# Layer with SSM, pooling and attention branches, gated merge and convolutional feed-forward

A Trainium2 kernel in Tile, and a series of changes to it. Each change is traced through the code, then its result is given.

The kernel takes 1152 tokens in three chunks of 384 columns and keeps features on the partitions. Phase one normalises the input, projects it through `w_in`, and runs the state-space, pooling and attention branches; later phases gate and merge them, apply the output projection and run a feed-forward network with a three-tap convolution. Each large product is three float32r matmuls over a high and a low part of both operands, accumulated in PSUM banks of tags `c` and `s`, four banks each. SBUF tiles come from tagged pools with fixed slot counts, and intermediates pass through DRAM tiles. The semaphores that order the engines and DMAs are derived from the order in which the code reads and writes each tile.

## The inputs

The reference program's inputs, by name, type and shape:

~~~text
x_prompt: float32 [1, 1024, 1024]
x_sample: float32 [8, 16, 1024]
mem_prompt: float32 [1, 256, 1024]
cache_mem_k: float32 [1, 8, 256, 4, 64]
cache_mem_v: float32 [1, 8, 256, 4, 64]
state_ssm_re: float32 [1, 8, 32, 64]
state_ssm_im: float32 [1, 8, 32, 64]
state_pool: float32 [1, 8, 15, 256]
state_conv: float32 [1, 8, 2, 2816]
g_pre1: float32 [1, 1024]
w_in: float32 [1, 1024, 1024]
ssm_lam_re: float32 [1, 32, 64]
ssm_lam_im: float32 [1, 32, 64]
ssm_log_dt: float32 [1, 32]
ssm_b_re: float32 [1, 32, 64, 16]
ssm_b_im: float32 [1, 32, 64, 16]
ssm_c_re: float32 [1, 32, 16, 64]
ssm_c_im: float32 [1, 32, 16, 64]
ssm_d: float32 [1, 512]
w_glu: float32 [1, 512, 512]
b_glu: float32 [1, 512]
w_pool: float32 [1, 4, 64, 64]
pool_scale: float32 [1, 256]
g_mem: float32 [1, 1024]
w_mem_k: float32 [1, 1024, 256]
w_mem_v: float32 [1, 1024, 256]
w_gate: float32 [1, 1024, 3072]
b_gate: float32 [1, 3072]
w_br_ssm: float32 [1, 512, 1024]
w_br_pool: float32 [1, 256, 1024]
w_br_mem: float32 [1, 256, 1024]
w_out: float32 [1, 1024, 1024]
g_post1: float32 [1, 1024]
g_pre2: float32 [1, 1024]
w_ffn_up: float32 [1, 1024, 5632]
w_dw: float32 [1, 3, 2816]
b_dw: float32 [1, 2816]
w_ffn_down: float32 [1, 2816, 1024]
g_post2: float32 [1, 1024]
~~~

## The kernel

This version passes the check below. Parts that the changes do not touch are left out, as marked.

~~~python
from contextlib import ExitStack
import concourse.bass as bass
import concourse.tile as tile
from concourse import mybir
from concourse.masks import make_identity
F32 = mybir.dt.float32
F32R = mybir.dt.float32r
I32 = mybir.dt.int32
AF = mybir.ActivationFunctionType
OP = mybir.AluOpType
AX = mybir.AxisListType
PSUM = bass.MemoryType.PSUM
DRAM = bass.MemoryType.DRAM
NT = 1152
NFF = 22
EPS = 1e-6
NSG = 6
V_GPRE1, V_GPRE2, V_GMEM, V_BGATE, V_BGLU = 0, 8, 16, 24, 48
V_PSCALE, V_D, V_WDW, V_BDW, V_GPOST1, V_GPOST2, V_N = 52, 54, 58, 124, 146, 154, 162
C_INV, C_INVW, C_E16, C_N = 0, 32, 34, 50
LOG2E = 1.4426950408889634
LN2_HI, LN2_LO = 0.693145751953125, 1.42860682030941723212e-6
INV2PI = 0.15915494309189535
PI2_1, PI2_2, PI2_3 = 6.28125, 1.93500518798828125e-3, 3.0199159819567e-7
RMAGIC = 12582912.0
class K:
    def __init__(self, tc, ctx, I, O, dbg=None):
        self.tc, self.nc, self.ctx, self.I, self.O = tc, tc.nc, ctx, I, O
        self.dbg = dbg or {}
        self.const = ctx.enter_context(tc.tile_pool(name="const", bufs=1))
        self.mp = ctx.enter_context(tc.tile_pool(name="m", bufs=9))
        self.raw = ctx.enter_context(tc.tile_pool(name="raw", bufs=3))
        self.w1 = ctx.enter_context(tc.tile_pool(name="w1", bufs=6))
        self.dram = ctx.enter_context(tc.tile_pool(name="dram", bufs=1, space=DRAM))
        self.ps = ctx.enter_context(tc.tile_pool(name="ps", bufs=4, space=PSUM))
    def pc(self):
        return self.ps.tile([128, 512], F32, tag="c", name="pc")
    def sm(self):
        return self.ps.tile([128, 512], F32, tag="s", name="ps")
    def mtile(self, shape, dt=F32, name="mt"):
        return self.mp.tile(shape, dt, tag="m", name=name)
    def rawtile(self, shape, name="rawt"):
        return self.raw.tile(shape, F32, tag="raw", name=name)
    def dump(self, name, ap):
        if name in self.dbg:
            self.nc.sync.dma_start(self.dbg[name], ap)
    def split(self, hi, lo, src, eng=None):
        nc = self.nc
        nc.scalar.activation(hi, src, AF.Copy)
        (eng or nc.vector).tensor_sub(lo, src, hi)
    def load_raw(self, src, shape=(128, 8, 128)):
        r = self.rawtile(list(shape))
        self.nc.sync.dma_start(r, src)
        return r
    def load_w(self, src, shape=(128, 8, 128), pool=None, tag="w", dst=None, r=None):
        pool = pool or self.w1
        if r is None:
            r = self.load_raw(src, shape)
        if dst is None:
            dst = [pool.tile(list(shape), F32R, tag=tag, name=n) for n in ("whi", "wlo")]
        self.split(dst[0], dst[1], r)
        return dst
    def rsqrt(self, pool, ss, n):
        nc = self.nc
        v = pool.tile([128, n], F32, tag="rs_v", name="rs_v", bufs=2)
        nc.vector.tensor_scalar(v, ss, 1.0 / 1024, EPS, op0=OP.mult, op1=OP.add)
        y = pool.tile([128, n], F32, tag="rs_y", name="rs_y", bufs=2)
        t = pool.tile([128, n], F32, tag="rs_t", name="rs_t", bufs=2)
        ti, yi = t.bitcast(I32), y.bitcast(I32)
        nc.vector.tensor_scalar(ti, v.bitcast(I32), 1, None, op0=OP.logical_shift_right)
        nc.vector.tensor_scalar(yi, ti, -1, 1597463007, op0=OP.mult, op1=OP.add)
        for _ in range(3):
            nc.vector.scalar_tensor_tensor(t, y, -0.5, y, op0=OP.mult, op1=OP.mult)
            nc.vector.tensor_mul(t, t, v)
            nc.vector.scalar_tensor_tensor(y, t, 1.5, y, op0=OP.add, op1=OP.mult)
        return y
    def row_bcast(self, pool, rs, n, bank=None):
        nc = self.nc
        d = pool.tile([128, n, 128], F32, tag="tmp", name="diag")
        nc.vector.tensor_mul(d, self.ident[:, None, :].to_broadcast([128, n, 128]),
                             rs[:, :, None].to_broadcast([128, n, 128]))
        b = (self.sm() if bank is None else bank)[:, 0:n * 128]
        nc.tensor.matmul(b, self.ones, d.rearrange("p t n -> p (t n)"), start=True, stop=True)
        return b
    def mm3(self, out, whi, wlo, xhi, xlo, start, stop):
        nc = self.nc
        nc.tensor.matmul(out, whi, xhi, start=start, stop=False)
        nc.tensor.matmul(out, whi, xlo, start=False, stop=False)
        nc.tensor.matmul(out, wlo, xhi, start=False, stop=stop)
    def consts(self):
        nc, c = self.nc, self.const
        self.vec = c.tile([128, V_N], F32, name="vec")
        nc.scalar.dma_start(self.vec, self.I["vec"])
        self.cst = c.tile([128, C_N], F32, name="cst")
        nc.scalar.dma_start(self.cst, self.I["cst"])
        self.ident = c.tile([128, 128], F32, name="ident")
        make_identity(nc, self.ident)
        self.ones = c.tile([128, 128], F32, name="ones")
        nc.gpsimd.memset(self.ones, 1.0)
    def feat_split(self, x, hi, lo, col, ks):
        nc = self.nc
        for k in ks:
            g = self.vec[:, col + k:col + k + 1]
            nc.scalar.activation(hi[:, k, :], x[:, k, :], AF.Copy, scale=g)
            nc.vector.scalar_tensor_tensor(lo[:, k, :], x[:, k, :], g, hi[:, k, :], op0=OP.mult, op1=OP.subtract)
    def feat_rms(self, P, x, n, engs):
        nc = self.nc
        ss = self.sm()[:, 0:n]
        for a in range(4):
            sq = P.tile([128, 2, n * 128], F32, tag="sq", name="sq")
            xa = x[:, 2 * a:2 * a + 2]
            if engs[a] is nc.scalar:
                nc.scalar.activation(sq, xa, AF.Square)
            else:
                engs[a].tensor_mul(sq, xa, xa)
            for k in range(2):
                for t in range(n):
                    nc.tensor.matmul(ss[:, t:t + 1], sq[:, k, t * 128:t * 128 + 128], self.ones[:, 0:1],
                                     start=(a, k, t) == (0, 0, 0), stop=(a, k, t) == (3, 1, n - 1))
        return self.rsqrt(P, ss, n)
    def h_load(self, c):
        x = self.mtile([128, 8, 384], F32, "xT")
        for a in range(4):
            self.nc.sync.dma_start(x[:, 2 * a:2 * a + 2], self.I["xT"][c][:, 2 * a:2 * a + 2])
        return x
    def h_split(self, x):
        hi = self.mtile([128, 8, 384], F32R, "hhi")
        lo = self.mtile([128, 8, 384], F32R, "hlo")
        self.hhi.append(hi)
        self.hlo.append(lo)
        self.feat_split(x, hi, lo, V_GPRE1, range(8))
    def h_rms(self, P, c, x, engs):
        rs = self.feat_rms(P, x, 3, engs)
        self.nc.scalar.activation(self.rb[:, c, :], self.row_bcast(P, rs, 3), AF.Copy)
    def proj(self, w, c, nk, xhi, xlo, wk=0, bank=None):
        whi, wlo = w
        b = (self.pc() if bank is None else bank)[:, 0:384]
        for kt in range(nk):
            self.mm3(b, whi[:, wk + kt, :], wlo[:, wk + kt, :], xhi(kt, c), xlo(kt, c), kt == 0, kt == nk - 1)
        return b
    def hx(self):
        return (lambda kt, c: self.hhi[c][:, kt, :]), (lambda kt, c: self.hlo[c][:, kt, :])
    @staticmethod
    def ch(c):
        return slice(c * 384, c * 384 + 384)
    def z_tile(self, w, c):
        return self.proj(w, c, 8, *self.hx())
    def scaled(self, P, c, b):
        sg = P.tile([128, 384], F32, tag="sg", name="sg")
        self.nc.vector.tensor_mul(sg, b, self.rb[:, c, :])
        return sg
    @staticmethod
    def pieces(c):
        return (((0, 2, 0, 144, 0), (2, 1, 0, 96, 288)),
                ((2, 1, 96, 144, 0), (3, 2, 0, 144, 48), (5, 1, 0, 48, 336)),
                ((5, 1, 48, 144, 0), (6, 2, 0, 144, 96)))[c]
    def mem_load(self):
        x = self.mtile([128, 8, 256], F32, "mem")
        for a in range(2):
            self.nc.sync.dma_start(x[:, 4 * a:4 * a + 4], self.I["memT"][:, 4 * a:4 * a + 4])
        return x
    def mem_prep(self, P, x):
        nc = self.nc
        mhi = self.mtile([128, 8, 256], F32R, "mhi")
        mlo = self.mtile([128, 8, 256], F32R, "mlo")
        self.feat_split(x, mhi, mlo, V_GMEM, range(8))
        rs = self.feat_rms(P, x, 2, [nc.gpsimd] * 4)
        rsm = P.tile([128, 2], F32, tag="rsm", name="rsm")
        nc.vector.tensor_copy(rsm, rs)
        rbs = P.tile([128, 256], F32, tag="find", name="rbs")
        nc.scalar.activation(rbs, self.row_bcast(P, rsm, 2), AF.Copy)
        return mhi, mlo, rsm, rbs
    def mem_kv(self, P, mem, nm, ws):
        nc = self.nc
        mhi, mlo, rs, rbs = mem
        kvs = P.tile([128, 2, 256], F32, tag="tmp", name="kvs")
        kv = [self.sm()[:, 0:256] for _ in range(2)]
        for h in range(2):
            whi, wlo = ws[h]
            for o in range(2):
                sl = slice(o * 128, o * 128 + 128)
                for k in range(4):
                    kt = 4 * h + k
                    if nm == "mk":
                        self.mm3(kv[o], whi[:, k, sl], wlo[:, k, sl], mhi[:, kt, :], mlo[:, kt, :], kt == 0, kt == 7)
                    else:
                        self.mm3(kv[o], mhi[:, kt, sl], mlo[:, kt, sl], whi[:, k, :], wlo[:, k, :], kt == 0, kt == 7)
        for o in range(2):
            if nm == "mk":
                nc.vector.tensor_mul(kvs[:, o, :], kv[o], rbs)
            else:
                nc.scalar.activation(kvs[:, o, :], kv[o], AF.Copy, scale=rs[:, o:o + 1])
        nc.sync.dma_start(self.O[nm], kvs)
    def start(self, P, pair, done):
        nc = self.nc
        self.hhi, self.hlo = [], []
        sh = (128, 4, 256)
        I = self.I
        V, G = nc.vector, nc.gpsimd
        x0 = self.h_load(0)
        rw = [self.load_raw(I["w_in"][m]) for m in pair]
        xm = self.mem_load()
        w = [self.load_w(None, r=rw[0])]
        self.h_split(x0)
        w.append(self.load_w(None, r=rw[1]))
        self.h_rms(P, 0, x0, (V, G, V, G))
        for i in range(2):
            done(pair[i], 0, self.z_tile(w[i], 0))
        x1 = self.h_load(1)
        wk = [self.load_w(I["w_mk"][h], sh) for h in range(2)]
        mem = self.mem_prep(P, xm)
        self.mem_kv(P, mem, "mk", wk)
        self.h_split(x1)
        self.h_rms(P, 1, x1, [G] * 4)
        for i in range(2):
            done(pair[i], 1, self.z_tile(w[i], 1))
        x2 = self.h_load(2)
        wv = [self.load_w(I["w_mv"][h], sh) for h in range(2)]
        self.mem_kv(P, mem, "mv", wv)
        self.h_split(x2)
        self.h_rms(P, 2, x2, [G] * 4)
        for i in range(2):
            done(pair[i], 2, self.z_tile(w[i], 2))
    def ssm_params(self, P):
        nc = self.nc
        V = nc.vector
        self.pp = pp = P
        par = pp.tile([128, 3, 16], F32, name="par", tag="par")
        nc.scalar.dma_start(par, self.I["lam"])
        lr, li = par[:, 0, :], par[:, 1, :]
        self.sm_n = 0
        def T(shape=(128, 16)):
            self.sm_n += 1
            return pp.tile(list(shape), F32, name=f"pr{self.sm_n}", tag=f"pr{self.sm_n}", bufs=1)
# ... lines 235 to 248 left out
        dt, mag, x = T(), T(), T()
        V.tensor_copy(x, par[:, 2, :])
        exp(dt, x)
        V.tensor_mul(x, lr, dt)
# ... lines 253 to 272 left out
        def cpow(dst, src, by):
            n = dst[1] - dst[0]
            d, s = slice(9 - dst[1], 9 - dst[0]), slice(9 - src[1], 9 - src[0])
            by = 8 - by
            br = PW[:, 0, by:by + 1, :].to_broadcast([128, n, 16])
            bi = PW[:, 1, by:by + 1, :].to_broadcast([128, n, 16])
            V.tensor_mul(t1[:, :n], PW[:, 0, s], br)
            V.tensor_mul(t2[:, :n], PW[:, 1, s], bi)
            V.tensor_sub(PW[:, 0, d], t1[:, :n], t2[:, :n])
            V.tensor_mul(t1[:, :n], PW[:, 0, s], bi)
            V.tensor_mul(t2[:, :n], PW[:, 1, s], br)
            V.tensor_add(PW[:, 1, d], t1[:, :n], t2[:, :n])
# ... lines 285 to 306 left out
        self.bc = bc = P.tile([128, 4, 16, 16], F32, tag="bc", name="bc")
        nc.sync.dma_start(bc, self.I["bc"])
        tm = P.tile([128, 576], F32, tag="tg", name="tm")[:, :512].rearrange("p (i b c) -> p i b c", i=2, b=16)
        G = nc.gpsimd
# ... lines 311 to 320 left out
        self.h0 = P.tile([128, 2, 16, 8], F32, tag="h0", name="h0")
        nc.sync.dma_start(self.h0, self.I["st"])
        self.fin = P.tile([128, 2, 16], F32, tag="fin", name="fin")
        self.find = P.tile([128, 2, 16, 8], F32, tag="find", name="find")
# ... lines 325 to 327 left out
    def ssm_table(self, P, q):
        V = self.nc.vector
        bq = slice(4 * q, 4 * q + 4)
        W = self.ar[2][:, 1024 * (q % 2):1024 * (q % 2) + 1024].rearrange("p (i b k) -> p i b k", i=2, b=4)
        for i in range(2):
            V.tensor_copy(W[:, i, :, 0], self.w8[i][:, bq])
        L = 1
        while L < 128:
            br = W[:, 0, :, L - 1:L].to_broadcast([128, 4, L])
            bi = W[:, 1, :, L - 1:L].to_broadcast([128, 4, L])
            a = P.tile([128, 256], F32, tag="tw", name="wa")[:, :4 * L].rearrange("p (b k) -> p b k", b=4)
            b = P.tile([128, 256], F32, tag="tw", name="wb")[:, :4 * L].rearrange("p (b k) -> p b k", b=4)
# ... lines 340 to 348 left out
    def ssm_prep(self, P, q):
        nc = self.nc
        G, V = nc.gpsimd, nc.vector
        bq = slice(4 * q, 4 * q + 4)
        PW = self.PW
        def pw(i, t0, n):
            return PW[:, i, t0:t0 + n, bq].rearrange("p t b -> p b t")[:, :, :, None].to_broadcast([128, 4, n, 16])
        def cf(a, n):
            return a[:, bq, None, :].to_broadcast([128, 4, n, 16])
        br, bi = cf(self.bb[:, 0], 8), cf(self.bb[:, 1], 8)
        BA = self.ar[2][:, 2048:3072].rearrange("p (i b t c) -> p i b t c", i=2, b=4, t=8)
        tm = P.tile([128, 576], F32, tag="tg", name="tg")[:, :512].rearrange("p (b t c) -> p b t c", b=4, t=8)
# ... lines 361 to 367 left out
        CA = P.tile([128, 2, 4, 9, 16], F32, tag="CA", name="CA")
        tm = P.tile([128, 576], F32, tag="tg", name="tg").rearrange("p (b t c) -> p b t c", b=4, t=9)
# ... lines 370 to 376 left out
        BAT = ar[:, 0:1024].rearrange("p (b i n) -> p b i n", b=4, i=2)
# ... lines 378 to 400 left out
        gs = P.tile([128, 128], F32, tag="gs", name="gs")
# ... lines 402 to 404 left out
        DG = self.DG[q]
        nc.sync.dma_start(DG[0:8].rearrange("s c (g d) -> (c g) s d", g=8), gs.rearrange("p (s c) -> p s c", s=8))
        Ts = P.tile([128, 8, 128], F32, tag="CA", name="Ts")
# ... lines 408 to 411 left out
    def ssm_main(self, P, q, D, prep):
        nc = self.nc
        G, V = nc.gpsimd, nc.vector
        BAT, Cs, Tq, W = prep
        U = P.tile([128, 8, 144], F32, tag="U", name="U")
# ... lines 417 to 429 left out
        def tmp(n=512, w=4):
            return P.tile([128, 576], F32, tag="tmp", name="tmp")[:, :n].rearrange("p (b k) -> p b k", b=w)
        Vt = P.tile([128, 2, 4, 128], F32, tag="V", name="V")
# ... lines 433 to 440 left out
        R = tmp()
# ... lines 442 to 444 left out
        Y = Vt
# ... lines 446 to 448 left out
        Xs = P.tile([128, 4, 2, 144], F32, tag="Xs", name="Xs")
# ... lines 450 to 462 left out
        sm = P.tile([128, 4, 4, 8], F32, tag="sd", name="sd")
# ... lines 464 to 479 left out
        Yo = P.tile([128, 8, 144], F32, tag="Yo", name="Yo")
# ... lines 481 to 489 left out
        DY = self.dram.tile([8, 16, 8, 144], F32, tag="DY", name="DY", bufs=4)
        nc.sync.dma_start(DY.rearrange("o c g k -> (o c) g k"), Yo)
        return DY
    def ssm_out(self, P):
        nc = self.nc
        nc.scalar.dma_start(self.O["ssm_p"], self.fin)
        nc.scalar.dma_start(self.O["ssm_s"], self.find)
    def pool_load(self, P, pb):
        nc = self.nc
        E = P.tile([128, 8, 162], F32, tag="U", name="E")
        nc.gpsimd.memset(E[:, :, 0:2], 0.0)
        sp = P.tile([128, 8, 8, 2], F32, tag="pst", name="pst")
        nc.sync.dma_start(sp, self.I["pst"][pb])
        D = self.Dz[4 + pb].rearrange("j p k -> p j k")
        nc.sync.dma_start(E[:, :, 2:130], D[:, :, 0:128])
        dz = P.tile([128, 8, 16], F32, tag="pst", name="dz")
# ... lines 506 to 512 left out
    def shift_add(self, out, x, s, rows=slice(0, 128)):
        V = self.nc.vector
        if s < 8:
            V.tensor_add(out[rows, s:8, :], x[rows, s:8, :], x[rows, 0:8 - s, :])
            V.tensor_add(out[rows, 0:s, 1:162], x[rows, 0:s, 1:162], x[rows, 8 - s:8, 0:161])
        else:
            V.tensor_add(out[rows, :, 1:162], x[rows, :, 1:162], x[rows, :, 0:161])
    def pool_branch(self, P, pb, E):
        nc = self.nc
        V, G = nc.vector, nc.gpsimd
        def grow(src, s, rows=slice(0, 128)):
            t = P.tile([128, 8, 162], F32, tag={2: "Xs", 4: "Yo"}.get(s, "U"), name=f"S{s}")
            G.memset(t[rows, :, 0:1], 0.0)
            self.shift_add(t, src, s, rows)
            return t
        diff = P.tile([128, 8, 144], F32, tag="Xs" if pb else "Yo", name="diff")
        def fin(S, rows):
            w = self.cst[rows, C_INVW + pb:C_INVW + pb + 1]
            tab = self.cst[rows, C_INV + 16 * pb:C_INV + 16 * pb + 16].rearrange("p (j k) -> p j k", j=8)
            V.tensor_mul(S[rows, :, 2:4], S[rows, :, 2:4], tab)
            V.tensor_sub(diff[rows, :, 0:2], S[rows, :, 2:4], E[rows, :, 2:4])
            V.scalar_tensor_tensor(diff[rows, :, 2:128], S[rows, :, 4:130], w, E[rows, :, 4:130], op0=OP.mult, op1=OP.subtract)
            for k in range(2):
                V.scalar_tensor_tensor(diff[rows, :, 128 + k:144:2], S[rows, :, 132 + k:162:4], w,
                                       E[rows, :, 132 + k:162:4], op0=OP.mult, op1=OP.subtract)
# ... lines 538 to 552 left out
        wp = P.tile([128, 128], F32, tag="gs", name="wp")
        nc.sync.dma_start(wp, self.I["w_pool"][pb])
        for c in range(3):
            b = self.sm()[:, 0:384]
            nc.tensor.matmul(b, wp, df[:, self.ch(c)], start=True, stop=True)
            yp = P.tile([128, 384], F32, tag="tmp", name="ypool")
            nc.scalar.activation(yp, b, AF.Copy, scale=self.vec[:, V_PSCALE + pb:V_PSCALE + pb + 1])
            nc.sync.dma_start(self.Dpool[pb][:, self.ch(c)], yp)
    def attention_decode(self, P):
        nc = self.nc
        cq = P.tile([128, 768], F32, tag="CA", name="cq")
# ... lines 564 to 574 left out
        for b in range(8):
            if b % 2 == 0:
                ck = P.tile([128, 2, 2, 256], F32, tag="U", name="ck")
# ... lines 578 to 583 left out
        mx = P.tile([128, 4], F32, tag="mxd", name="mx")
# ... lines 585 to 587 left out
        rs = P.tile([128, 4], F32, tag="rsum", name="rsum")
        p = P.tile([128, 4, 256], F32, tag="bc", name="pd")
# ... lines 590 to 594 left out
        PT = P.tile([128, 4, 2, 128], F32, tag="V", name="PT")
# ... lines 596 to 603 left out
        for b in range(8):
            if b % 2 == 0:
                cv = P.tile([128, 2, 2, 256], F32, tag="U", name="cv")
# ... lines 607 to 611 left out
        ot = P.tile([128, 2, 8, 16], F32, tag="tmp", name="otd")
# ... lines 613 to 620 left out
    def attention(self, P, pools):
# ... lines 622 to 630 left out
        r = P.tile([128, 2, 256], F32, tag="tmp", name="kr")
        nc.sync.dma_start(r, self.O["mk"])
        self.split(Kh, Kl, r)
        for hp in range(2):
            r = P.tile([128, 8, 128], F32, tag="U", name="qr")
            nc.sync.dma_start(r, self.Dq[hp].rearrange("p (j k) -> p j k", j=8)[:, :, 0:128])
            self.split(Qh[:, hp], Ql[:, hp], r)
        r = P.tile([128, 2, 2, 2, 64], F32, tag="tmp", name="vr")
# ... lines 639 to 643 left out
        sel = P.tile([4, 4, 128], F32R, tag="tg", name="sel")
        nc.vector.tensor_copy(sel, self.ident[0:4, 0:4, None].to_broadcast([4, 4, 128]))
        mx = P.tile([128, 8, 2, 2], F32, tag="mx", name="mx")
# ... lines 647 to 664 left out
        for g in range(2):
            gs = slice(4 * g, 4 * g + 4)
            for hp in range(2):
                yt = P.tile([128, 4, 128], F32, tag="tmp", name="yt")
                yf = yt.rearrange("p j k -> p (j k)")
                for e in range(2):
# ... lines 671 to 682 left out
                    for m in range(2):
                        nc.tensor.matmul(o, va[:, m, 2 * hp + e, :], pT[:, m, :], start=m == 0, stop=m == 1)
                    nc.vector.reciprocal(yf[es], o[zs])
                    nc.vector.tensor_mul(yf[es], o[es], yf[es])
# ... lines 687 to 690 left out
    def phase1(self):
        nc, tc = self.nc, self.tc
        D = self.dram
        self.Dmem = D.tile([2, 128, NT], F32, name="Dmem")
        self.Dpool = D.tile([2, 128, NT], F32, name="Dpool")
        self.Dz = [D.tile([8, 128, 144], F32, name=f"Dz{m}") for m in range(6)]
        self.DG = [D.tile([16, 16, 128], F32, name=f"DG{q}") for q in range(4)]
        self.Dq = D.tile([2, 128, NT], F32, name="Dq")
        self.Dsg = D.tile([8 + NSG, 3, 128, 384], F32, name="Dsg")
        self.rbs = ExitStack()
        self.rb = self.rbs.enter_context(tc.tile_pool(name="rb", bufs=1)).tile([128, 3, 384], F32, name="rb")
        with ExitStack() as ctx:
            def pool(name, bufs):
                return ctx.enter_context(tc.tile_pool(name=name, bufs=bufs))
            P = _Multi(pool("p1", 1), {"U": pool("p1u", 2), "tmp": pool("p1m", 2), "sg": pool("p1s", 3),
                                       "tw": pool("p1w", 2), "pst": pool("p1t", 2)})
            P.alias = {"sq": "U"}
            def done(m, c, b):
                sg = self.scaled(P, c, b)
                if m >= 6:
                    nc.sync.dma_start(self.Dq[m - 6][:, self.ch(c)], sg)
                    return
                for j, n, k0, k1, col in self.pieces(c):
                    nc.sync.dma_start(self.Dz[m][j:j + n, :, k0:k1].rearrange("j p k -> p j k"),
                                      sg[:, col:col + n * (k1 - k0)].rearrange("p (j k) -> p j k", j=n))
            def z(m):
                w = self.load_w(self.I["w_in"][m])
                for c in range(3):
                    done(m, c, self.z_tile(w, c))
            zero = P.tile([128, 128], F32, tag="gs", name="zero")
            nc.gpsimd.memset(zero, 0.0)
            for q in range(4):
                nc.scalar.dma_start(self.DG[q][8:16].rearrange("s c n -> (s c) n"), zero)
            self.pout = P.tile([128, 2, 8, 18], F32, tag="pout", name="pout")
            self.start(P, (0, 1), done)
            self.ssm_params(P)
            for m in (2, 3, 6, 7, 4, 5):
                z(m)
            self.DY = []
            prep = [self.ssm_prep(P, q) for q in range(2)]
            for q in range(4):
                self.DY.append(self.ssm_main(P, q, self.Dz[q], prep[q]))
                if q < 2:
                    prep.append(self.ssm_prep(P, q + 2))
            self.ssm_out(P)
            def pools(pb):
                self.pool_branch(P, pb, self.pool_load(P, pb))
            self.attention(P, [lambda: pools(0), lambda: pools(1)])
            nc.sync.dma_start(self.O["pool"], self.pout)
            for f in range(8 + NSG):
                m = 8 + f if f < 8 else f - 8
                with tc.high_priority():
                    gw = self.load_w(self.I["w_gate"][m])
                for c in range(3):
                    b = self.proj(gw, c, 8, *self.hx())
                    with tc.high_priority():
                        nc.sync.dma_start(self.Dsg[f, c], self.gate(P, m, b, c))
    def gate(self, P, m, b, c):
        sg = self.scaled(P, c, b)
        self.nc.scalar.activation(sg, sg, AF.Sigmoid, bias=self.vec[:, V_BGATE + m:V_BGATE + m + 1])
        return sg
    def load_gate(self, P, f, c):
        sg = P.tile([128, 384], F32, tag="pl", name="sgl")
        self.nc.sync.dma_start(sg, self.Dsg[f, c])
        return sg
    def load_op(self, P, D, nk, c, ssm=False):
        op = []
        for k in range(nk):
            r = self.rawtile([128, 384], "br")
            if ssm:
                for j, n, k0, k1, col in self.pieces(c):
                    for i in range(n):
                        self.nc.sync.dma_start(r[:, col + 144 * i:col + 144 * i + k1 - k0],
                                               D[k][7 - j - i, :, :, k0:k1].rearrange("c g k -> (c g) k"))
            else:
                self.nc.sync.dma_start(r, D[k][:, self.ch(c)])
            op.append(self.split_op(P, r))
        return op
    def split_op(self, P, r):
        t = [P.tile([128, 384], F32R, tag="op", name=n) for n in ("ohi", "olo")]
        self.split(t[0], t[1], r)
        return t
    @staticmethod
    def opx(op):
        return (lambda kt, c: op[c][kt][0]), (lambda kt, c: op[c][kt][1])
    def glu(self, P, w, c):
# ... lines 777 to 779 left out
        for o in range(4):
            b = self.proj(w[o // 2], c, 4, lambda kt, c: y[kt][0], lambda kt, c: y[kt][1], wk=4 * (o % 2))
            sg = P.tile([128, 384], F32, tag="sg", name="sg")
            nc.scalar.activation(sg, b, AF.Sigmoid, bias=self.vec[:, V_BGLU + o:V_BGLU + o + 1])
            ys = P.tile([128, 384], F32, tag="pl", name="ys")
# ... lines 785 to 787 left out
        return out
    def branch(self, P, gw, bw, nk, wk, g, f, c, x):
        if gw is None:
            sg = self.load_gate(P, 8 + f, c)
        else:
            sg = self.gate(P, 8 * g + f, self.proj(gw, c, 8, *self.hx()), c)
        b = self.proj(bw, c, nk, *x, wk=wk, bank=self.sm())
        m = self.merged[c][:, f, :]
        if g == 2:
            self.nc.vector.tensor_mul(m, b, sg)
        else:
            self.nc.vector.tensor_mul(sg, b, sg)
            self.nc.gpsimd.tensor_add(m, m, sg)
    def phase_g(self):
        nc, tc = self.nc, self.tc
        with ExitStack() as ctx:
            def pool(name, bufs):
                return ctx.enter_context(tc.tile_pool(name=name, bufs=bufs, reuse_waits="tile"))
            P = _Multi(pool("gp", 1), {"op": pool("gop", 30), "sg": pool("gsg", 4), "pl": pool("gpl", 3)})
# ... lines 807 to 834 left out
    def phase_o(self):
        nc, tc = self.nc, self.tc
        V, G = nc.vector, nc.gpsimd
        self.Dx2 = self.dram.tile([3, 8, 128, 384], F32, name="Dx2")
        self.h2hi, self.h2lo = [], []
        with ExitStack() as ctx:
            def pool(name, bufs):
                return ctx.enter_context(tc.tile_pool(name=name, bufs=bufs, reuse_waits="tile"))
            P = _Multi(pool("o", 1), {"wm": pool("owm", 6), "sq": pool("osq", 2), "ssa": pool("oss", 2), "x": pool("ox", 4)})
# ... lines 844 to 853 left out
            def sumsq(f, src, ss):
                if f == 0:
                    nc.scalar.activation(ss, src, AF.Square)
                else:
                    sq = P.tile([128, 384], F32, tag="sq", name="sq")
                    nc.scalar.activation(sq, src, AF.Square)
                    G.tensor_add(ss, ss, sq)
            def rms_row(ss):
                s3 = self.sm()[:, 0:3]
                for t in range(3):
                    nc.tensor.matmul(s3[:, t:t + 1], ss[:, t * 128:t * 128 + 128], self.ones[:, 0:1], start=True, stop=True)
                return self.row_bcast(P, self.rsqrt(P, s3, 3), 3)
            for c in range(3):
                oT = self.merged[c]
                ss = P.tile([128, 384], F32, tag="ssa", name="ssa")
                for f in range(8):
                    b = self.proj(ws[f], c, 8, lambda kt, c: mh[c][0][:, kt, :], lambda kt, c: mh[c][1][:, kt, :])
                    nc.scalar.activation(oT[:, f, :], b, AF.Copy)
                    sumsq(f, b, ss)
                rb = rms_row(ss)
                ss2 = P.tile([128, 384], F32, tag="ssa", name="ss2")
                for f in range(8):
                    if f % 2 == 0:
                        x = P.tile([128, 2, 384], F32, tag="x", name="x")
                        nc.sync.dma_start(x, self.I["xT"][c][:, f:f + 2])
                    V.scalar_tensor_tensor(oT[:, f, :], oT[:, f, :], self.vec[:, V_GPOST1 + f:V_GPOST1 + f + 1], rb,
                                           op0=OP.mult, op1=OP.mult)
                    V.tensor_add(oT[:, f, :], oT[:, f, :], x[:, f % 2, :])
                    if f % 2:
                        nc.sync.dma_start(self.Dx2[c, f - 1:f + 1].rearrange("f p n -> p f n"), oT[:, f - 1:f + 1])
                    sumsq(f, oT[:, f, :], ss2)
                rb = rms_row(ss2)
                hi = self.mtile([128, 8, 384], F32R, "h2hi")
                lo = self.mtile([128, 8, 384], F32R, "h2lo")
                self.h2hi.append(hi)
                self.h2lo.append(lo)
                for f in range(8):
                    V.scalar_tensor_tensor(oT[:, f, :], oT[:, f, :], self.vec[:, V_GPRE2 + f:V_GPRE2 + f + 1], rb,
                                           op0=OP.mult, op1=OP.mult)
                    self.split(hi[:, f, :], lo[:, f, :], oT[:, f, :])
    def phase_f(self):
        nc, tc = self.nc, self.tc
        V, G = nc.vector, nc.gpsimd
        self.yacc = [self.mtile([128, 8, 384], F32, f"yacc{c}") for c in range(3)]
        hx = (lambda kt, c: self.h2hi[c][:, kt, :]), (lambda kt, c: self.h2lo[c][:, kt, :])
        with ExitStack() as ctx:
            def pool(name, bufs):
                return ctx.enter_context(tc.tile_pool(name=name, bufs=bufs, reuse_waits="tile"))
            P = _Multi(pool("f", 1), {"ax": pool("fa", 2), "act": pool("fact", 4), "cv": pool("fcv", 2)})
            P.alias = {"sq": "ax", "tmp": "fin"}
            cst = P.tile([128, NFF, 2, 8], F32, tag="cst", name="cstate")
            nc.sync.dma_start(cst, self.I["cstate"])
            stash = P.tile([128, NFF, 2, 17], F32, tag="stash", name="stash")
            class S:
                pass
            def begin(ff):
                s = S()
                s.ff = ff
                s.aw = self.load_w(self.I["w_up"][ff])
                s.gw = self.load_w(self.I["w_up"][NFF + ff])
                s.dw = None
                s.ax = P.tile([128, 10, 144], F32, tag="ax", name="ax")
                s.t = P.tile([128, NT], F32, tag="cv", name="cv")
                s.hi = None
                s.g = {}
                return s
            def wd(s, k):
                return self.vec[:, V_WDW + k * NFF + s.ff:V_WDW + k * NFF + s.ff + 1]
            def up_a(s, c):
                ab = self.proj(s.aw, c, 8, *hx)
                axf = s.ax.rearrange("p j k -> p (j k)")
                nc.scalar.activation(axf[:, 288 + c * 384:672 + c * 384], ab, AF.Copy)
                nc.scalar.activation(s.t[:, self.ch(c)], ab, AF.Identity, scale=wd(s, 2),
                                     bias=self.vec[:, V_BDW + s.ff:V_BDW + s.ff + 1])
            def conv(s):
                ax, t = s.ax, s.t
                axf = ax.rearrange("p j k -> p (j k)")
                G.tensor_copy(ax[:, 0:2, 1:144], ax[:, 8:10, 0:143])
                G.memset(ax[:, 0:2, 0:1], 0.0)
                G.tensor_copy(ax[:, 0:2, 128:144:2], cst[:, s.ff])
                G.tensor_copy(stash[:, s.ff], ax[:, 8:10, 127:144])
                V.scalar_tensor_tensor(t, axf[:, 0:1152], wd(s, 0), t, op0=OP.mult, op1=OP.add)
                V.scalar_tensor_tensor(t, axf[:, 144:1296], wd(s, 1), t, op0=OP.mult, op1=OP.add)
                nc.scalar.activation(t, t, AF.Gelu_apprx_tanh)
                s.dw = self.load_w(self.I["w_down"][s.ff], (128, 1024), pool=self.w2)
            def up_g(s, c):
                s.g[c] = self.proj(s.gw, c, 8, *hx)
            def act(s, c):
                if s.hi is None:
                    s.hi = P.tile([128, NT], F32R, tag="act", name="ahi")
                    s.lo = P.tile([128, NT], F32R, tag="act", name="alo")
                t, ch = s.t, self.ch(c)
                V.tensor_mul(t[:, ch], t[:, ch], s.g[c])
                self.split(s.hi[:, ch], s.lo[:, ch], t[:, ch])
            def down(ss, c, f):
                b = self.sm()[:, 0:384]
                fs = slice(f * 128, f * 128 + 128)
                for i, s in enumerate(ss):
                    self.mm3(b, s.dw[0][:, fs], s.dw[1][:, fs], s.hi[:, self.ch(c)], s.lo[:, self.ch(c)],
                             i == 0, i == len(ss) - 1)
                dst = self.yacc[c][:, f, :]
                if ss[0].ff == 0:
                    nc.scalar.activation(dst, b, AF.Copy)
                else:
                    V.tensor_add(dst, dst, b)
            def final_sum(c, last):
                y = self.yacc[c]
                sa = {}
                sb = P.tile([128, 2, 384], F32, tag="stash", name="ssf")
                for f in range(8):
                    down(last, c, f)
                    i = 0
                    if i not in sa:
                        sa[i] = sb[:, i]
                        nc.scalar.activation(sa[i], y[:, f, :], AF.Square)
                        continue
                    sq = P.tile([128, 384], F32, tag="sq", name="sq")
                    nc.scalar.activation(sq, y[:, f, :], AF.Square)
                    with tc.high_priority():
                        (V if i else G).tensor_add(sa[i], sa[i], sq)
                ss = sums[c] = self.sm()[:, 0:3]
                for i in sa:
                    for t in range(3):
                        nc.tensor.matmul(ss[:, t:t + 1], sa[i][:, t * 128:t * 128 + 128], self.ones[:, 0:1],
                                         start=(i, t) == (0, 0), stop=(i, t) == (len(sa) - 1, 2))
            def final_out(c):
                y = self.yacc[c]
                with tc.high_priority():
                    rb = self.row_bcast(P, self.rsqrt(P, sums[c], 3), 3, self.pc())
                order = tc.keep_in_program_order if c == 2 else lambda i: i
                add = None
                for f in range(8):
                    if f % 2 == 0:
                        if c < 2:
                            x2 = self.w1.tile([128, 2, 384], F32, tag="w", name="x2r")
                        elif f < 6:
                            x2 = self.rawtile([128, 2, 384], "x2r")
                        else:
                            x2 = P.tile([128, 2, 384], F32, tag="cv", name="x2r")
                        nc.sync.dma_start(x2, self.Dx2[c, f:f + 2].rearrange("f p n -> p f n"))
                    order(V.scalar_tensor_tensor(y[:, f, :], y[:, f, :], self.vec[:, V_GPOST2 + f:V_GPOST2 + f + 1], rb,
                                                 op0=OP.mult, op1=OP.mult))
                    if f % 2 == 0:
                        add = lambda f=f, x2=x2: order(V.tensor_add(y[:, f, :], y[:, f, :], x2[:, 0, :]))
                    else:
                        add()
                        G.tensor_add(y[:, f, :], y[:, f, :], x2[:, 1, :])
                    if c == 2 and f % 2:
                        nc.sync.dma_start(self.O["y"][c, f - 1], y[:, f - 1])
                        nc.sync.dma_start(self.O["y"][c, f], y[:, f])
                    elif f % 2:
                        nc.sync.dma_start(self.O["y"][c, f - 1:f + 1].rearrange("f p n -> p f n"), y[:, f - 1:f + 1])
            sums = {}
            s0, s1 = begin(0), begin(1)
            for c in range(2):
# ... lines 1009 to 1043 left out
            def gate(c):
                for s in last:
                    up_g(s, c)
                    act(s, c)
# ... lines 1048 to 1055 left out
class _Multi:
    def __init__(self, base, by_tag):
        self.base, self.by, self.alias = base, by_tag, {}
    def tile(self, shape, dt, tag=None, name=None, bufs=None):
        tag = self.alias.get(tag, tag)
        p = self.by.get(tag, self.base)
        kw = {"bufs": bufs} if bufs else {}
        return p.tile(shape, dt, tag=tag, name=name, **kw)
def emit(tc, I, O, dbg=None, stop=99):
    with ExitStack() as ctx:
# ... lines 1066 to 1075 left out
        with tc.tile_pool(name="w2", bufs=4, reuse_waits="tile") as w2:
# ... lines 1077 to 1081 left out
def _rows():
    import numpy as np
    r = np.zeros((8, 144), np.int64)
    for j in range(8):
        r[j, :128] = 8 * np.arange(128) + j
        k = np.arange(16)
        r[j, 128:] = 1024 + (k // 2) * 16 + 8 * (k % 2) + j
    return r.ravel()
# ... lines 1090 to 1100 left out
    def cols(v):
        return v.reshape(-1, 128).T
# ... lines 1103 to 1116 left out
    def wt(w):
        kk, m = w.shape
        return c(w.reshape(kk // 128, 128, m // 128, 128).transpose(2, 1, 0, 3))
    def grp(w, n):
        m = w.shape[0]
        return c(w.reshape(m // n, n, *w.shape[1:]).transpose(0, 2, 1, 3, 4).reshape(m // n, 128, n * w.shape[2], 128))
# ... lines 1123 to 1139 left out
    def gn(v):
        v = v.reshape(16, 128, *v.shape[2:])
        return v.swapaxes(0, 1)
# ... lines 1143 to 1157 left out
_OUT = {"y": (3, 8, 128, 384), "mk": (128, 2, 256), "mv": (128, 2, 256), "ssm_p": (128, 2, 16),
# ... lines 1159 to 1166 left out
    def ung(v):
        v = v.swapaxes(0, 1)
        return v.reshape(32, 64, *v.shape[2:])
# ... lines 1170 to 1180 left out
def kernel(**inputs):
    import concourse.bacc as bacc
    from concourse.bass_utils import run_bass_kernel_spmd
    nc = bacc.Bacc("TRN2", target_bir_lowering=False, num_devices=1)
    arrays = _layout(inputs)
    I = {n: nc.dram_tensor(f"in_{n}", a.shape, mybir.dt.from_np(a.dtype), kind="ExternalInput").ap()
         for n, a in arrays.items()}
    O = {n: nc.dram_tensor(f"out_{n}", s, F32, kind="ExternalOutput").ap() for n, s in _OUT.items()}
    with tile.TileContext(nc, schedule_with_timeline_sim=True) as tc:
        emit(tc, I, O)
    r = run_bass_kernel_spmd(nc, [{f"in_{n}": a for n, a in arrays.items()}], core_ids=[0])
    return _unlayout({n: r.results[0][f"out_{n}"] for n in _OUT})
~~~

## The check

Each version is built for the chip and then run in the instruction-level simulator with its race detector on. The run must end, and the outputs must be finite and agree with the reference within bounds. A version can fail by a data race (a PSUM bank conflict among them), a semaphore race, a deadlock, NaN or inf, wrong values, a read of memory that it has not written, or a refusal by the build. The simulator fills memory that was never written with NaN and refuses most reads of bytes that still belong to an earlier tile. Tile gives a tile its slot at its first write; tiles of one tag take their slots in the order in which the code first writes them, while other ready work may be reordered; a deadlock over slots is found when the kernel is built.

## Change 1, to the kernel above

~~~diff
--- before.py
+++ after.py
@@ -900,7 +900,7 @@
             def pool(name, bufs):
                 return ctx.enter_context(tc.tile_pool(name=name, bufs=bufs, reuse_waits="tile"))
             P = _Multi(pool("f", 1), {"ax": pool("fa", 2), "act": pool("fact", 4), "cv": pool("fcv", 2)})
-            P.alias = {"sq": "ax", "tmp": "fin"}
+            P.alias = {"sq": "ax", "tmp": "cst", "act2": "ax"}
             cst = P.tile([128, NFF, 2, 8], F32, tag="cst", name="cstate")
             nc.sync.dma_start(cst, self.I["cstate"])
             stash = P.tile([128, NFF, 2, 17], F32, tag="stash", name="stash")
@@ -958,13 +958,13 @@
                     V.tensor_add(dst, dst, b)
             def final_sum(c, last):
                 y = self.yacc[c]
+                ss = sums[c] = self.sm()[:, 0:3]
                 sa = {}
-                sb = P.tile([128, 2, 384], F32, tag="stash", name="ssf")
                 for f in range(8):
                     down(last, c, f)
-                    i = 0
+                    i = f % 2 if c == 2 else 0
                     if i not in sa:
-                        sa[i] = sb[:, i]
+                        sa[i] = P.tile([128, 384], F32, tag="act2", name="ssf")
                         nc.scalar.activation(sa[i], y[:, f, :], AF.Square)
                         continue
                     sq = P.tile([128, 384], F32, tag="sq", name="sq")
~~~

In `final_sum` the change first-names `ss` ahead of the loop, keeps two partial sums when `c == 2`, draws them through `act2` as `ax`, and aliases `tmp` to `cst`. Two things are to be checked: whether the tile `cst` has had its last read when `diag` needs its slot, and whether the two `ax` slots cover `sa[0]`, `sa[1]` and `sq` at `c == 2`.

`row_bcast` takes `d` from `tag="tmp"`, now `cst`: one slot of pool `f`, which must hold 352 floats per partition for `cstate` and 384 for `diag`. `cst` is read by `G.tensor_copy(ax[:, 0:2, 128:144:2], cst[:, s.ff])` in `conv`. `diag` depends on `sums[c]`, which depends on `y`, and `y` accumulates every `ff` through the `s.hi` that follows its `conv`. All those reads lie upstream of `diag`, so this slot comes free.

Pool `fa` gives `ax` two slots. At `c == 2`, `f = 0` writes `sa[0]` and `f = 1` writes `sa[1]`, both in `ax`, and both are last read by the matmuls behind the loop. At `f = 2` the tile `sq`, also `ax`, asks for a third slot.

`sa[0]` is freed after matmuls that follow the adds of `f = 2, 4, 6`, and the first of these reads this very `sq`. `sa[1]` is freed after the adds of `f = 3, 5, 7`, whose `sq` tiles are first written later. Neither slot can come free before `sq` is written, and `sq` cannot be written without one.

Verdict: it deadlocks.

Result: the version deadlocked.

~~~text
DeadlockException: Deadlock detected!
Tile sq_14458 (needed by I-14459, InstActivation from kernel.py::971) is waiting for a slot of tag 'ax' of pool 'fa' (bufs=2); all of that tag's slots are held by ssf_14438, ssf_14448.
If the tiles on a line above must be live at the same time, raise bufs= for their tag or give some of them another tag.
  line 1189, in kernel: with tile.TileContext(nc, schedule_with_timeline_sim=True) as tc:
~~~

## Change 2, to the kernel above

~~~diff
--- before.py
+++ after.py
@@ -900,7 +900,7 @@
             def pool(name, bufs):
                 return ctx.enter_context(tc.tile_pool(name=name, bufs=bufs, reuse_waits="tile"))
             P = _Multi(pool("f", 1), {"ax": pool("fa", 2), "act": pool("fact", 4), "cv": pool("fcv", 2)})
-            P.alias = {"sq": "ax", "tmp": "fin"}
+            P.alias = {"sq": "ax", "tmp": "cst"}
             cst = P.tile([128, NFF, 2, 8], F32, tag="cst", name="cstate")
             nc.sync.dma_start(cst, self.I["cstate"])
             stash = P.tile([128, NFF, 2, 17], F32, tag="stash", name="stash")
@@ -956,26 +956,25 @@
                     nc.scalar.activation(dst, b, AF.Copy)
                 else:
                     V.tensor_add(dst, dst, b)
-            def final_sum(c, last):
+            def final_sum(c, last, fs=range(8)):
                 y = self.yacc[c]
-                sa = {}
-                sb = P.tile([128, 2, 384], F32, tag="stash", name="ssf")
-                for f in range(8):
+                if c not in sums:
+                    sums[c] = self.sm()[:, 0:3]
+                ss = sums[c]
+                for f in fs:
                     down(last, c, f)
-                    i = 0
-                    if i not in sa:
-                        sa[i] = sb[:, i]
-                        nc.scalar.activation(sa[i], y[:, f, :], AF.Square)
-                        continue
-                    sq = P.tile([128, 384], F32, tag="sq", name="sq")
-                    nc.scalar.activation(sq, y[:, f, :], AF.Square)
-                    with tc.high_priority():
-                        (V if i else G).tensor_add(sa[i], sa[i], sq)
-                ss = sums[c] = self.sm()[:, 0:3]
-                for i in sa:
+                    if f % 2 == 0:
+                        sq = P.tile([128, 2, 384], F32, tag="sq", name="sq")
+                    nc.scalar.activation(sq[:, f % 2], y[:, f, :], AF.Square)
+                    k = f % 2
+                    if c < 2:
+                        if f % 2 == 0:
+                            continue
+                        G.tensor_add(sq[:, 0], sq[:, 0], sq[:, 1])
+                        k = 0
                     for t in range(3):
-                        nc.tensor.matmul(ss[:, t:t + 1], sa[i][:, t * 128:t * 128 + 128], self.ones[:, 0:1],
-                                         start=(i, t) == (0, 0), stop=(i, t) == (len(sa) - 1, 2))
+                        nc.tensor.matmul(ss[:, t:t + 1], sq[:, k, t * 128:t * 128 + 128], self.ones[:, 0:1],
+                                         start=t == 0 and f == (1 if c < 2 else 0), stop=(f, t) == (7, 2))
             def final_out(c):
                 y = self.yacc[c]
                 with tc.high_priority():
~~~

The change makes `final_sum` add each square, or each summed pair, into `ss` by matmuls inside the `f` loop, and aliases `tmp` to `cst`. Two things are to be checked: whether the one `start` per chunk makes all three columns of `ss` begin afresh and then accumulate, and whether `ss`, held across the `down` calls, leaves them enough banks of tag `s`.

The first matmul into each `ss` has `t == 0` and `f` equal to 1 for `c < 2` or 0 for `c == 2`; it alone carries `start`. `sm()` hands out `[128, 512]` fp32, one whole 2 KiB bank, and the 128 columns of `sq` make the output span all four quadrants. The Trainium skill's page "PSUM — Partial Sum Buffer" states that such a matmul clears the bank's written-bits there, and that later ones overwrite where a bit is clear and add where it is set. Columns 1 and 2 therefore begin by overwriting, and 12 matmuls, or 24 at `c == 2`, sum all eight `f`.

Tag `s` has four banks. An `ss` is held from its first matmul until `rsqrt` reads it, so three chunks hold at most three. `down` needs one, which `V.tensor_add(dst, dst, b)` frees without waiting for later code, and `final_out` broadcasts through `self.pc()`. One bank always remains.

`diag`, now in the slot of `cst`, depends on `y`, which accumulates every `ff` after its `conv` has read `cst`. Each `sq` is last read within its own pair of `f`, so the two `ax` slots come free in turn.

Verdict: it passes the check.

Result: the version passed the check.

## Change 3, to the kernel above

~~~diff
--- before.py
+++ after.py
@@ -958,20 +958,18 @@
                     V.tensor_add(dst, dst, b)
             def final_sum(c, last):
                 y = self.yacc[c]
+                ss = sums[c] = self.sm()[:, 0:3]
                 sa = {}
-                sb = P.tile([128, 2, 384], F32, tag="stash", name="ssf")
                 for f in range(8):
                     down(last, c, f)
-                    i = 0
+                    i = f % 2 if c == 2 else 0
                     if i not in sa:
-                        sa[i] = sb[:, i]
+                        sa[i] = P.tile([128, 384], F32, tag="act2", name="ssf")
                         nc.scalar.activation(sa[i], y[:, f, :], AF.Square)
                         continue
                     sq = P.tile([128, 384], F32, tag="sq", name="sq")
                     nc.scalar.activation(sq, y[:, f, :], AF.Square)
-                    with tc.high_priority():
-                        (V if i else G).tensor_add(sa[i], sa[i], sq)
-                ss = sums[c] = self.sm()[:, 0:3]
+                    (V if i else G).tensor_add(sa[i], sa[i], sq)
                 for i in sa:
                     for t in range(3):
                         nc.tensor.matmul(ss[:, t:t + 1], sa[i][:, t * 128:t * 128 + 128], self.ones[:, 0:1],
~~~

The change replaces `sb` in `final_sum` by tiles of tag `act2`, two when `c == 2`, names `ss` before the loop, and drops the high priority of the adds. Two things are to be checked: whether the `start` and `stop` flags make one group per column of `ss` over all of `sa`, and whether tag `act2` has a slot for every `sa` tile live at once.

At `c == 2` the loop over `sa` issues 2 × 3 = 6 matmuls; `start` stands on `(0, 0)` and `stop` on `(1, 2)`. That `start` clears the written-bits of the whole bank of `ss`, so columns 1 and 2 overwrite at `i = 0`, and all three columns add at `i = 1`. The flags are right. Naming `ss` early takes no bank, since its first write is still behind the loop.

`P.alias` has no entry for `act2`, so the tag falls to the base pool `f` with `bufs` 1. At `c == 2`, `f = 0` writes `sa[0]` into that slot, and `sa[1]` at `f = 1` must wait until the matmuls behind the loop have read `sa[0]`.

Those matmuls need the adds of `f = 2, 4, 6`. Tag `sq` is `ax`, two slots. The `sq` of `f = 2` and `f = 4` are added and freed; those of `f = 3` and `f = 5` stay, because their adds need `sa[1]`. Both slots are now held and the `sq` of `f = 6` has none. `sa[0]` waits for that `sq`, that `sq` for `sa[1]`, and `sa[1]` for `sa[0]`: a deadlock.

Verdict: it deadlocks.

Result: the version deadlocked.

~~~text
DeadlockException: Deadlock detected!
Tile ssf_14446 (needed by I-14447, InstActivation from kernel.py::968) is waiting for a slot of tag 'act2' of pool 'f' (bufs=1); all of that tag's slots are held by ssf_14436.
Tile sq_14500 (needed by I-14501, InstActivation from kernel.py::971) is waiting for a slot of tag 'ax' of pool 'fa' (bufs=2); all of that tag's slots are held by sq_14467, sq_14489.
If the tiles on a line above must be live at the same time, raise bufs= for their tag or give some of them another tag.
  line 1187, in kernel: with tile.TileContext(nc, schedule_with_timeline_sim=True) as tc:
~~~

## Change 4, to the kernel above

~~~diff
--- before.py
+++ after.py
@@ -103,35 +103,39 @@
             g = self.vec[:, col + k:col + k + 1]
             nc.scalar.activation(hi[:, k, :], x[:, k, :], AF.Copy, scale=g)
             nc.vector.scalar_tensor_tensor(lo[:, k, :], x[:, k, :], g, hi[:, k, :], op0=OP.mult, op1=OP.subtract)
-    def feat_rms(self, P, x, n, engs):
-        nc = self.nc
+    def feat_rms(self, P, x, n):
+        nc = self.nc
+        sq = [P.tile([128, 2, n * 128], F32, tag=t, name="sq") for t in ("U", "U", "CA", "V")]
+        for a in range(4):
+            xa = x[:, 2 * a:2 * a + 2]
+            if a % 2 == 0:
+                nc.scalar.activation(sq[a], xa, AF.Square)
+            else:
+                nc.vector.tensor_mul(sq[a], xa, xa)
+                nc.gpsimd.tensor_add(sq[a - 1], sq[a - 1], sq[a])
+        nc.vector.tensor_add(sq[0], sq[0], sq[2])
+        s = sq[1][:, 0]
+        nc.vector.tensor_add(s, sq[0][:, 0], sq[0][:, 1])
         ss = self.sm()[:, 0:n]
-        for a in range(4):
-            sq = P.tile([128, 2, n * 128], F32, tag="sq", name="sq")
-            xa = x[:, 2 * a:2 * a + 2]
-            if engs[a] is nc.scalar:
-                nc.scalar.activation(sq, xa, AF.Square)
-            else:
-                engs[a].tensor_mul(sq, xa, xa)
-            for k in range(2):
-                for t in range(n):
-                    nc.tensor.matmul(ss[:, t:t + 1], sq[:, k, t * 128:t * 128 + 128], self.ones[:, 0:1],
-                                     start=(a, k, t) == (0, 0, 0), stop=(a, k, t) == (3, 1, n - 1))
-        return self.rsqrt(P, ss, n)
-    def h_load(self, c):
-        x = self.mtile([128, 8, 384], F32, "xT")
-        for a in range(4):
+        for t in range(n):
+            nc.tensor.matmul(ss[:, t:t + 1], s[:, t * 128:t * 128 + 128], self.ones[:, 0:1], start=True, stop=True)
+        with self.tc.high_priority():
+            return self.rsqrt(P, ss, n)
+    def h_load(self, c, ks=range(4), x=None):
+        if x is None:
+            x = self.mtile([128, 8, 384], F32, "xT")
+        for a in ks:
             self.nc.sync.dma_start(x[:, 2 * a:2 * a + 2], self.I["xT"][c][:, 2 * a:2 * a + 2])
         return x
-    def h_split(self, x):
-        hi = self.mtile([128, 8, 384], F32R, "hhi")
-        lo = self.mtile([128, 8, 384], F32R, "hlo")
-        self.hhi.append(hi)
-        self.hlo.append(lo)
-        self.feat_split(x, hi, lo, V_GPRE1, range(8))
-    def h_rms(self, P, c, x, engs):
-        rs = self.feat_rms(P, x, 3, engs)
-        self.nc.scalar.activation(self.rb[:, c, :], self.row_bcast(P, rs, 3), AF.Copy)
+    def h_tiles(self):
+        self.hhi.append(self.mtile([128, 8, 384], F32R, "hhi"))
+        self.hlo.append(self.mtile([128, 8, 384], F32R, "hlo"))
+    def h_split(self, x, ks=range(8)):
+        self.feat_split(x, self.hhi[-1], self.hlo[-1], V_GPRE1, ks)
+    def h_rms(self, P, c, x):
+        rs = self.feat_rms(P, x, 3)
+        with self.tc.high_priority():
+            self.nc.scalar.activation(self.rb[:, c, :], self.row_bcast(P, rs, 3), AF.Copy)
     def proj(self, w, c, nk, xhi, xlo, wk=0, bank=None):
         whi, wlo = w
         b = (self.pc() if bank is None else bank)[:, 0:384]
@@ -164,7 +168,7 @@
         mhi = self.mtile([128, 8, 256], F32R, "mhi")
         mlo = self.mtile([128, 8, 256], F32R, "mlo")
         self.feat_split(x, mhi, mlo, V_GMEM, range(8))
-        rs = self.feat_rms(P, x, 2, [nc.gpsimd] * 4)
+        rs = self.feat_rms(P, x, 2)
         rsm = P.tile([128, 2], F32, tag="rsm", name="rsm")
         nc.vector.tensor_copy(rsm, rs)
         rbs = P.tile([128, 256], F32, tag="find", name="rbs")
@@ -196,37 +200,42 @@
         self.hhi, self.hlo = [], []
         sh = (128, 4, 256)
         I = self.I
-        V, G = nc.vector, nc.gpsimd
-        x0 = self.h_load(0)
-        rw = [self.load_raw(I["w_in"][m]) for m in pair]
+        x0 = self.h_load(0, (0,))
+        rw = [self.load_raw(I["w_in"][pair[0]])]
+        self.h_load(0, (1, 2, 3), x0)
+        rw.append(self.load_raw(I["w_in"][pair[1]]))
+        x1 = self.h_load(1)
         xm = self.mem_load()
+        self.h_tiles()
+        self.h_split(x0, (0, 1))
         w = [self.load_w(None, r=rw[0])]
-        self.h_split(x0)
+        self.h_split(x0, range(2, 8))
+        done(pair[0], 0, self.z_tile(w[0], 0))
         w.append(self.load_w(None, r=rw[1]))
-        self.h_rms(P, 0, x0, (V, G, V, G))
+        done(pair[1], 0, self.z_tile(w[1], 0))
+        self.h_rms(P, 0, x0)
+        self.h_tiles()
+        self.h_split(x1)
+        wk = [self.load_w(I["w_mk"][h], sh) for h in range(2)]
+        x2 = self.h_load(2)
         for i in range(2):
-            done(pair[i], 0, self.z_tile(w[i], 0))
-        x1 = self.h_load(1)
-        wk = [self.load_w(I["w_mk"][h], sh) for h in range(2)]
+            done(pair[i], 1, self.z_tile(w[i], 1))
+        self.h_rms(P, 1, x1)
         mem = self.mem_prep(P, xm)
         self.mem_kv(P, mem, "mk", wk)
-        self.h_split(x1)
-        self.h_rms(P, 1, x1, [G] * 4)
-        for i in range(2):
-            done(pair[i], 1, self.z_tile(w[i], 1))
-        x2 = self.h_load(2)
+        self.h_tiles()
+        self.h_split(x2)
         wv = [self.load_w(I["w_mv"][h], sh) for h in range(2)]
-        self.mem_kv(P, mem, "mv", wv)
-        self.h_split(x2)
-        self.h_rms(P, 2, x2, [G] * 4)
         for i in range(2):
             done(pair[i], 2, self.z_tile(w[i], 2))
+        self.h_rms(P, 2, x2)
+        self.mem_kv(P, mem, "mv", wv)
     def ssm_params(self, P):
         nc = self.nc
         V = nc.vector
         self.pp = pp = P
         par = pp.tile([128, 3, 16], F32, name="par", tag="par")
-        nc.scalar.dma_start(par, self.I["lam"])
+        nc.sync.dma_start(par, self.I["lam"])
         lr, li = par[:, 0, :], par[:, 1, :]
         self.sm_n = 0
         def T(shape=(128, 16)):
@@ -719,10 +728,11 @@
                     done(m, c, self.z_tile(w, c))
             zero = P.tile([128, 128], F32, tag="gs", name="zero")
             nc.gpsimd.memset(zero, 0.0)
-            for q in range(4):
-                nc.scalar.dma_start(self.DG[q][8:16].rearrange("s c n -> (s c) n"), zero)
             self.pout = P.tile([128, 2, 8, 18], F32, tag="pout", name="pout")
             self.start(P, (0, 1), done)
+            nc.sync.dma_start(self.cst, self.I["cst"])
+            for q in range(4):
+                nc.sync.dma_start(self.DG[q][8:16].rearrange("s c n -> (s c) n"), zero)
             self.ssm_params(P)
             for m in (2, 3, 6, 7, 4, 5):
                 z(m)
~~~

The change reorders the loads, splits, projections and norms in `start`, has `feat_rms` add squares before its matmuls, and moves several DMAs to the sync queue. Two things are to be checked: whether the nine slots of tag `m` serve the new order of first writes, and whether `rb[:, c, :]` is written before the `scaled` call inside `done` reads it.

Tag `m` is first written in the order `x0`, `x1`, `xm`, two `hhi`/`hlo` pairs, `x2`, `mhi`, `mlo`, and the third pair: twelve tiles for nine slots. `mlo`, the tenth, takes the slot of `x0`, last read in `h_rms(P, 0, x0)`. The third pair takes those of `x1`, last read in `h_rms(P, 1, x1)`, and `xm`, last read in `mem_prep`. All these reads stand earlier in the code, so the nine slots serve.

`done` begins with `sg = self.scaled(P, c, b)`, and `scaled` runs `self.nc.vector.tensor_mul(sg, b, self.rb[:, c, :])`. The row is written by the activation in `h_rms`. The new `start` calls `done(pair[0], 0, ...)` and `done(pair[1], 0, ...)` first and `self.h_rms(P, 0, x0)` after them.

Dependencies follow the order of the code, so this is a read followed by a write: the write must wait for the read, and the read waits for nothing in `rb`. The first `tensor_mul` takes 384 floats per partition from a tile that nobody has filled. Chunks 1 and 2 have the same inversion, but chunk 0 comes first. A chip would scale by leftover bytes.

Verdict: it reads memory that it has not written, or goes out of bounds.

Result: the version read memory that it had not written, or went out of bounds.

~~~text
RuntimeError: Attempt to read data for sbuf tensor rb_100 (id: 10) accessed memory that's uninitialized
~~~

## Change 5, to the kernel above

~~~diff
--- before.py
+++ after.py
@@ -719,10 +719,11 @@
                     done(m, c, self.z_tile(w, c))
             zero = P.tile([128, 128], F32, tag="gs", name="zero")
             nc.gpsimd.memset(zero, 0.0)
-            for q in range(4):
-                nc.scalar.dma_start(self.DG[q][8:16].rearrange("s c n -> (s c) n"), zero)
             self.pout = P.tile([128, 2, 8, 18], F32, tag="pout", name="pout")
             self.start(P, (0, 1), done)
+            nc.sync.dma_start(self.cst, self.I["cst"])
+            for q in range(4):
+                nc.sync.dma_start(self.DG[q][8:16].rearrange("s c n -> (s c) n"), zero)
             self.ssm_params(P)
             for m in (2, 3, 6, 7, 4, 5):
                 z(m)
~~~

The change moves the four zero-fills of `DG` behind `start` and onto the sync queue, and adds a load of `self.cst` there. Two things are to be checked: whether `zero` holds its `gs` slot until all four DMAs have read it and `DG[q][8:16]` is filled before its readers, and whether the added write of `self.cst` is ordered against the load in `consts` and every reader.

`zero` is filled by `nc.gpsimd.memset(zero, 0.0)` in tag `gs`, one slot of pool `p1`. Between the memset and the four moved DMAs only `pout`, `start` and the load of `self.cst` come, and `start` with its helpers takes no tile of `gs`. The next printed `gs` tile is the one in `ssm_prep`, later in the code, so its first write waits until all four reads of `zero` have completed. Each DMA fills `DG[q][8:16]`, 8 × 16 rows of 128 floats; `ssm_prep` itself stores to `DG[0:8]`, which is disjoint. `ssm_prep` is called after these fills, so a read of them there is a tracked read after write.

`self.cst` is one tile with two writers: the scalar-queue load in `consts` and the sync-queue load here. The Trainium skill's page "DMA: Bandwidth & Descriptors" states that only the completion semaphore orders two DMAs. The tracked write after write gives the second load that wait, and both bring the same `I["cst"]`. `start` reads `self.vec`, not `self.cst`; the `w` and `tab` of `pool_branch` are read later in the code and so wait for the second load.

Verdict: it passes the check.

Result: the version passed the check.
